# A change to a kernel

A Trainium2 kernel in raw Bass. Each change is traced through the code before it is run; then its result is given, and at the end why.

## The inputs

From the reference program:

~~~python
D_MODEL = 1024
BATCH = 1
SEQ = 256
DEPTH = 2
HEAD_DIM = 64
NSA_HEADS = 8
NSA_KV_GROUPS = 2
NSA_HPG = NSA_HEADS // NSA_KV_GROUPS
MOBA_HEADS = 8
CMP_STRIDE = 16
CMP_LEN = 2 * CMP_STRIDE
CMP_HIDDEN = 128
SEL_BLOCK = 64
SEL_TOPK = 16
WINDOW = 512
MOBA_BLOCK = 256
MOBA_TOPK = 3
Q_CHUNK = 128
ROPE_THETA = 10000.0
D_FF = -(-8 * D_MODEL // (3 * 256)) * 256
NEG = -1e30
FORCE_SCORE = 1e4
NSA_QW = NSA_HEADS * HEAD_DIM
NSA_KVW = NSA_KV_GROUPS * HEAD_DIM
NSA_GATEW = NSA_HEADS * 3
MOBA_W = MOBA_HEADS * HEAD_DIM
BRANCH_GATEW = 2 * D_MODEL
IN_SPLITS = (NSA_QW, NSA_KVW, NSA_KVW, NSA_KVW, NSA_KVW, NSA_KVW, NSA_KVW, NSA_GATEW, MOBA_W, MOBA_W, MOBA_W, BRANCH_GATEW)
IN_COLS = NSA_QW + 6 * NSA_KVW + NSA_GATEW + 3 * MOBA_W + BRANCH_GATEW
CHUNK = 64
Q_BLOCK = 128
MEM_LEN = 256
NORM_EPS = 1e-6
D_FF_2 = 2816
DIFF_HEADS = 4
DIFF_HEAD_DIM = 64
DIFF_V_DIM = 2 * DIFF_HEAD_DIM
SB_HEADS = 8
SB_HEAD_DIM = 64
A_QK_WIDTH = 2 * DIFF_HEADS * DIFF_HEAD_DIM
def setup_inputs(seed=0):
    out = dict(first_inputs(seed))
    for name, value in second_inputs(seed + 1).items():
        if name != "x":
            out[name + "_2"] = value
    return out
def setup_inputs(seed=0):
    import zlib
    import numpy as np
    out = dict(_drawn_inputs(seed))
    spreads = {}
    factors = {'norm_mix': 8.0,
     'norm_ffn': 5.013,
     'nsa_q_gain': 8.0,
     'nsa_k_gain': 8.0,
     'nsa_cmp_pe': 3.975,
     'moba_q_gain': 8.0,
     'moba_k_gain': 8.0,
     'ffn_norm_2': 3.946,
     'mix_norm_2': 3.044,
     'diff_q_norm_2': 7.067,
     'diff_k_norm_2': 7.668,
     'diff_subln_2': 7.844,
     'mla_q_norm_2': 8.0,
     'mla_kv_norm_2': 8.0,
     'mla_qk_norm_q_2': 8.0,
     'mla_qk_norm_k_2': 8.0,
     'xm_norm_2': 8.0,
     'xm_mem_norm_2': 8.0,
     'xm_q_norm_2': 8.0,
     'xm_k_norm_2': 8.0}
    for name, (base, spread) in spreads.items():
        noise = np.random.default_rng([zlib.crc32(name.encode()), seed]).standard_normal(out[name].shape)
        drawn = base * np.exp(spread * noise) if base else spread * noise
        out[name] = __import__('jax').numpy.asarray(drawn.astype(out[name].dtype))
    for name, factor in factors.items():
        out[name] = (out[name] * factor).astype(out[name].dtype)
    return out
~~~

## The kernel

This version passes the check below. Parts that the changes do not touch are left out, as marked.

~~~python
from contextlib import ExitStack
import numpy as np
import concourse.bass as bass
from concourse import mybir
ALU = mybir.AluOpType
ACT = mybir.ActivationFunctionType
AX = mybir.AxisListType
F32 = mybir.dt.float32
F32R = mybir.dt.float32r
I32 = mybir.dt.int32
BF16 = mybir.dt.bfloat16
P = 128
D, S, L = 1024, 256, 2
DC = D // P
TT = S // P
DFF = 2816
FC = DFF // P
HD = 64
# ... lines 19 to 22 left out
C_KC, C_VC, C_KS, C_VS, C_KW, C_VW, C_G, C_QB, C_KB, C_VB, C_BR = (
# ... lines 24 to 41 left out
ATT, FILL, SIDE, ROTATING = (0, 1), (2, 3), (6, 7), (0, 1, 2, 3, 4, 5)
# ... lines 43 to 46 left out
WARM_NORM, WARM_HEAD, WARM_FIRST = 30, 8, 22
# ... lines 48 to 50 left out
CONSTS = (("ident", 128), ("ones", 128), ("tri", 128), ("inv", 32), ("causal", 384),
# ... lines 52 to 68 left out
CONST_AT, N_CONST = offsets(CONSTS)
COL_AT, N_COL = offsets(COLS)
ROW_AT, N_ROW = offsets(ROWS)
class Tally:
    def __init__(self, sems, known):
        self.sems, self.known = sems, known
        self.count, self.marks, self.last, self.banks = {}, {}, {}, {}
    def sig(self, name, *keys, by=1):
        n = self.count[name] = self.count.get(name, 0) + by
        for key in keys:
            assert key not in self.marks, key
            self.marks[key] = (name, n)
        self.last[name.split("_")[0]] = (name, n)
        return self.sems(name), by
    def at(self, key):
        if self.known is None:
            return self.sems("dve_step"), 1
# ... lines 86 to 92 left out
def weight_panels(w):
    out = []
    def rows(a):
        return a.rearrange("(c p) n -> p c n", p=P)
    def group(name, g, a, c0, c1, deep=4):
        v = rows(a)
# ... lines 99 to 103 left out
    def wide(name, a, width, deep=4):
        for g, c in enumerate(range(0, a.shape[1], width)):
            group(name, g, a, c, min(c + width, a.shape[1]), deep)
    def between(first, stage, every, skip=2):
        groups = [key for l, i in ADA_GROUPS.get(stage, ()) for key in ((l, i, 0), (l, i, 1))]
        dense = out[first:]
        del out[first:]
        for n, panel in enumerate(dense):
            if n >= skip and (n - skip) % every == 0 and groups:
                l, i, half = groups.pop(0)
                src = rows(w["w_ada"][l])[:, 4 * half:4 * half + 4, 512 * i:512 * i + 512]
# ... lines 115 to 117 left out
    def ffn(f, gate, up, down):
        first = len(out)
        for i in range(FC // 2):
            for n in range(2):
                src = [rows(a)[:, 4 * n:4 * n + 4, 256 * i:256 * i + 256] for a in (gate, up)]
                out.append(((("up", f), i, n), "split", list(enumerate(src))))
        wide(("ffnout", f), down, 512, DOWN)
        between(first, ("ffn", f), 2, 3)
    for i in ADA_FIRST:
        for n in range(2):
            src = rows(w["w_ada"][0])[:, 4 * n:4 * n + 4, 512 * i:512 * i + 512]
# ... lines 129 to 131 left out
    for l in range(L):
        win = w["w_in"][l]
        for i in ORDER:
# ... lines 135 to 137 left out
            if i == 0:
                for kv, name in enumerate(("nsa_cmp_k_w1", "nsa_cmp_v_w1")):
                    for n in range(2):
                        src = rows(w[name][l])[:, CMP // 2 * n:CMP // 2 * n + CMP // 2, :]
# ... lines 142 to 151 left out
        wide(("wout", l), w["w_out"][l], 512)
        win_ffn = w["w_ffn_in"][l]
        ffn(l, win_ffn[:, 0:DFF], win_ffn[:, DFF:2 * DFF], w["w_ffn_out"][l])
    for l in range(L):
# ... lines 156 to 159 left out
        if l == 0:
            wide("abin", w["ab_w_in_2"][0], 512)
            wide(("xkv", 0), w["xm_w_kv_2"][0], 512)
            wide(("wout", 2), w["ab_w_out_2"][0], 512)
            wide(("xq", 0), w["xm_w_q_2"][0], 512)
            wide(("xkv", 1), w["xm_w_kv_2"][1], 512)
        else:
            wide("dq", w["mla_w_dq_2"][0], 512)
            after_dq = len(out)
            wide("dkv", w["mla_w_dkv_2"][0], 512)
# ... lines 170 to 176 left out
            wide(("wout", 3), w["mla_w_o_2"][0], 512)
            wide(("xq", 1), w["xm_w_q_2"][1], 512)
        wide(("wout", 4 + l), w["xm_w_o_2"][l], 512)
        half_ffn(1)
    return out
def build(nc, w, known):
    out_t = w["out"].rearrange("(c p) t -> p c t", p=P)
    panels = weight_panels(w)
    split_keys = [key for key, kind, _ in panels if kind == "split" and key[0] != "ukv"]
    split_no = {key: n for n, key in enumerate(split_keys)}
    panel_no = {key: n for n, (key, _, _) in enumerate(panels)}
    ring_keys = [key for key, kind, _ in panels if kind != "aside"]
    ring_no = {key: n for n, key in enumerate(ring_keys)}
    with ExitStack() as ctx:
        def sb(name, shape, dt=F32):
            return ctx.enter_context(nc.sbuf_tensor(name, shape, dt))
# ... lines 193 to 196 left out
            return made[name]
        tally = Tally(sems, known)
        sig, at, own = tally.sig, tally.at, tally.own
# ... lines 200 to 206 stand in the diff
        prob_t = scores_area[:, 3:5, :]
        sq = sb("sq", [P, 2, 512])
        rot = sb("rot", [P, 2, 512])
        tabs = sb("tabs", [P, 5, 2, TT, HD])
        const = sb("const", [P, N_CONST])
# ... lines 212 to 223 left out
        scol = sb("scol", [P, DC])
        gcol = sb("gcol", [P, DC])
# ... lines 226 to 230 left out
        wt = sb("wt", [P, TT, 32])
# ... lines 232 to 238 left out
        qk_gain = sb("qk_gain", [MQ, 1])
        subln_gain = sb("subln_gain", [P, 1])
        idle = sb("idle", [P, 512], BF16)
# ... lines 242 to 248 stand in the diff
        (y_mix,) = overlay(("y_mix", [P, 2, YL], F32R))
        _, y_ab = overlay(("gap4", [P, 6144], F32), ("y_ab", [P, 2, DC, S], F32R))
        _, y_x0, _, y_x1 = overlay(("gap5", [P, 8192], F32), ("y_x0", [P, 2, 4, S], F32R),
# ... lines 252 to 258 stand in the diff
        aux = sb("aux", [P, 4096])
        psum = ctx.enter_context(nc.psum_tensor("psum", [P, 8, 512], F32))
        def con(name, rows_=P):
            a = CONST_AT[name]
            return const[0:rows_, a:a + dict(CONSTS)[name]]
# ... lines 264 to 269 left out
        ident, ones, tri = con("ident"), con("ones"), con("tri")
# ... lines 271 to 273 left out
        def store(key, which, m):
            if key[0] == "ukv":
                area = ukv_even[:, which, :] if key[1] % 2 == 0 else ukv_odd[which]
                return area[:, 0:m]
            return parts[:, split_no[key] % SPLITS, which, 0:m]
        def store_before(key):
            if key[0] == "ukv":
                first = ((("ffnout", 4), 1, len(DOWN) - 1), ("dkv", 0, 1))
# ... lines 282 to 289 left out
        def aside(key):
            _, kv, half = key
            a = 1024 * (2 * kv + half)
            return aux[:, a:a + 1024].rearrange("p (r n) -> p r n", n=P)
        class Splits:
            def __init__(self, one, ada=None, first=0):
                self.one, self.ada, self.next = one, ada, first
            def until(self, key, ahead=0, **how):
# ... lines 298 to 303 left out
                while self.next <= last:
                    name, kind, _ = panels[self.next]
# ... lines 306 to 431 left out
        def gain_of(st, c):
            kind, n = st
            if kind == "cross":
                return col("xm_norm_2", DC * n + c)
            return col("ffn_norm_2" if kind == "ffn" else "mix_norm_2", DC * (n - 2) + c)
        def mem_gain(l, c):
            return col("xm_mem_norm_2", DC * l + c)
# ... lines 439 to 453 left out
        for l in range(L):
            for st, nxt in ((("mix", l), ("wout", l)), (("ffn", l), ("ffnout", l))):
                SEQ.append((st, prev))
                prev = nxt
        for l in range(L):
            for st, nxt in ((("ffn", 2 + 2 * l), ("ffnout", 2 + 2 * l)),
                            (("mix", 2 + l), ("wout", 2 + l)), (("cross", l), ("wout", 4 + l)),
                            (("ffn", 3 + 2 * l), ("ffnout", 3 + 2 * l))):
                SEQ.append((st, prev))
                prev = nxt
        before = dict(SEQ)
        after = {prev: st for st, prev in SEQ}
        after[prev] = None
# ... lines 467 to 470 left out
        def _(sp):
# ... lines 472 to 474 left out
            for n, (key, _, sources) in enumerate(panels):
                if key not in ring_no:
                    l = key[0][1]
                    if l:
                        sp.wait_ge(*at(("x", ("ffnout", l - 1), DC - 1)))
# ... lines 480 to 491 left out
                if key == (("win", 0), ORDER[0], 1):
                    for name, dst, src in (
                            ("rows", rowsb[:], w["rows"].broadcast_to([P, N_ROW])),
                            ("masks", const[:, N_FIRST:N_CONST], w["const"][:, N_FIRST:N_CONST]),
# ... lines 496 to 498 left out
            for c in range(DC):
# ... lines 500 to 503 left out
        def _(pool):
# ... lines 505 to 518 left out
            pool.wait_ge(*at("loaded rows"))
# ... lines 520 to 540 left out
        def _(act):
# ... lines 542 to 577 left out
            def norm(st, first, shift, g=0):
                prior = ("h", norm_order[-1], "last") if norm_order else None
                norm_order.append(st)
                stats(st, x, squares, DC, D, lambda c: x_ready(st, c), prior,
# ... lines 582 to 588 left out
                normed_hi(st, range(DC) if prior else range(4, DC), h, shift)
# ... lines 590 to 754 left out
            def first_block(l):
                norm(("mix", l), ("win", l), lambda c: adac[:, l, c:c + 1], ORDER[0])
                pieces = {0: [(0, 8, HD, "nq")], 1: [(C_KS - 512, 2, HD, "ks")],
# ... lines 758 to 805 left out
                for i in range(HEADS + LAG + 1):
                    if i == 2:
# ... lines 808 to 810 left out
                        for g in range(2):
                            r = slice(HD * g, HD * g + HD)
# ... lines 813 to 840 left out
                    for _ in range(UNITS):
                        next(more, None)
                for _ in more:
# ... lines 844 to 853 left out
            def ffn(f):
# ... lines 855 to 864 left out
                for i in range(FC + 2):
                    if i < FC - 1:
                        splits.until((("up", f), i // 2, 1), 1 + i % 2)
                    if i < FC:
                        act.wait_ge(*at(("full", ("ffn", f, i))))
                    if 2 <= i < FC:
# ... lines 871 to 874 left out
                    if i == FC - 1:
                        splits.until((("up", f), i // 2, 1), 2)
                    if 1 <= i <= FC:
# ... lines 878 to 882 left out
                    if i >= 2:
                        act.wait_ge(*at(("product", f, i - 2)))
                        run(hid_hl[:, 0, i - 2, :], piece[:, (i - 2) % 4, :], ACT.Copy,
                            "act_hidden", ("hidden hi", f, i - 2))
                    if i == FC + 1:
                        splits.until((("up", f), FC // 2 - 1, 1), 3)
                act.preload_act_table_set(EXP_LN)
                splits.until((("ffnout", f), 1, 5))
                if plain(after[("ffnout", f)]):
                    raw_inputs(after[("ffnout", f)])
            def diff_mixer():
# ... lines 894 to 913 left out
                for c in range(DC):
# ... lines 915 to 938 left out
                for i in range(len(heads) + LAG + 1):
# ... lines 940 to 954 left out
                    for _ in range(beside_diff(i)):
                        next(more, None)
                more = kv_beside(0)
                for i in range(11):
# ... lines 959 to 981 left out
                    if i == 2:
                        for t in range(TT):
                            act.wait_ge(*at(("subln squares", t)))
                            rsqrt(wt[:, t, 16:20], wt[:, t, 20:24], P, "act_rs", ("subln rs", t))
                    for _ in range(2):
# ... lines 987 to 992 left out
                for _ in more:
# ... lines 994 to 1186 left out
        def _(pe):
            holder, opened = {}, {}
            whole = {st for st, _ in SEQ}
            def open_bank(key, pool=ROTATING):
                bank = min(pool, key=lambda b: opened.get(b, -1))
                if bank in holder:
                    pe.wait_ge(*at(("free", holder[bank])))
                holder[bank], opened[bank] = key, len(tally.banks)
                tally.banks[key] = bank
                return psum[:, bank, :]
            def open_pair(key):
                first = min((0, 2, 4), key=lambda b: max(opened.get(b, -1), opened.get(b + 1, -1)))
                for bank in (first, first + 1):
                    if bank in holder:
                        pe.wait_ge(*at(("free", holder[bank])))
                    holder[bank], opened[bank] = key, len(tally.banks)
                tally.banks[key] = first
                return psum[:, first:first + 2, :]
            def early_stats(st):
                def product_of_sum():
                    b = open_bank(("stats", st))
                    pe.wait_ge(*at(("squares sum", st)))
                    pe.matmul(b[:, 0:S], ones, squares[:, 0, :], start=True, stop=False,
                              skip_group_check=True)
                return product_of_sum
            def warm(n, out=None):
                out = psum[:, 7, 256:512] if out is None else out
# ... lines 1214 to 1219 stand in the diff
                    pe.wait_ge(*at(("free", holder.pop(bank))))
                opened[bank] = len(tally.banks)
                warm(n, psum[:, bank, 0:256])
            def stats(st, sq_t, chunks, first=0, b=None):
                b = open_bank(("stats", st)) if b is None else b
                for c in range(first, chunks):
                    pe.wait_ge(*at(("squares", st, c)))
                    mm = pe.matmul(b[:, 0:S], ones, sq_t[:, c, :], start=c == 0,
                                   stop=c == DC - 1 or c == chunks - 1, skip_group_check=True)
                mm.then_inc(*sig("pe_stats", *([] if chunks < DC and first == 0 and st in whole
                                               else [("full", ("stats", st))])))
                return b
            def product(out, wt_hl, act_hl, start, stop, weights_still=True):
                for n, (a, b) in enumerate(((0, 0), (0, 1), (1, 0)) if weights_still else
                                           ((0, 0), (1, 0), (0, 1))):
                    left, right = ((wt_hl[a], act_hl[b]) if weights_still else
                                   (act_hl[b], wt_hl[a]))
                    mm = pe.matmul(out, left, right, start=start and n == 0, stop=stop and n == 2,
# ... lines 1238 to 1247 stand in the diff
                b = open_bank(key, pool)
                pe.wait_ge(*at(("ada acc", l, i)))
                for j in range(4):
# ... lines 1251 to 1253 left out
            def whole_of(steps):
                for _ in steps:
                    pass
            def advance(steps, n):
                for _ in range(n):
# ... lines 1259 to 1279 left out
            def tokens_steps(name, g, depths, width, pieces, src, ready=None, pool=ROTATING):
                banks = [[open_bank(job(t), pool) for t in range(TT)] for _, _, job in pieces]
                k0 = 0
                for n, depth in enumerate(depths):
# ... lines 1284 to 1286 left out
                    for k in range(depth):
                        if ready is not None:
                            pe.wait_ge(*at(ready(k0 + k)))
                        for i, (c0, c1, job) in enumerate(pieces):
                            for t in range(TT):
                                last = n == len(depths) - 1 and k == depth - 1
                                mm = product(banks[i][t][:, 0:c1 - c0],
                                             [a[:, k, c0:c1] for a in hl],
                                             [src[:, a, k0 + k, P * t:P * t + P] for a in range(2)],
                                             k0 + k == 0, last, weights_still=False)
                                done = k == depth - 1 and i == len(pieces) - 1 and t == TT - 1
                                keys = [("full", job(t))] * last + [("used", key)] * done
                                if keys:
                                    mm.then_inc(*sig("pe_tokens", *keys))
# ... lines 1301 to 1307 stand in the diff
                        banks[j] = open_pair(jobs[j]) if j < wide else open_bank(jobs[j], pool)
                    return banks[j]
                if not wide and not lazy:
                    for j in range(len(jobs)):
                        bank_of(j)
# ... lines 1313 to 1315 left out
                k0 = 0
                for n, depth in enumerate(depths):
# ... lines 1318 to 1321 left out
                    if (wide or lazy) and (ready is None or name[0] == "ffnout"):
                        order.sort(key=lambda km: km[1] // 2)
                    if (apart or mid is not None) and n == len(depths) - 1:
                        order.sort(key=lambda km: km[1])
                    seen = -1
                    for k, m in order:
                        if mid is not None and n == len(depths) - 1 and (k, m) == (0, 2):
                            mid()
                        if ready is not None and k > seen:
                            pe.wait_ge(*at(ready(k0 + k)))
                            seen = k
                        c = P * m if name[0] != "up" else 256 * (m % 2) + P * (m // 2)
# ... lines 1334 to 1340 stand in the diff
                                         [src[:, a, k0 + k, :] for a in range(2)],
                                         k0 + k == 0 and m % 2 == 0, last)
                        done = k == depth - 1 and m == 2 * len(jobs) - 1
                        keys = ([("full", jobs[m // 2])] * (last and m % 2 == 1) +
# ... lines 1345 to 1349 left out
                    k0 += depth
            def plain_out(st, depths, src, ready=None, then=None, between=None):
                for g in range(2):
                    jobs = [(st, 2 * g + i) for i in range(2)]
# ... lines 1354 to 1360 stand in the diff
                                 else None, apart=g == 1)
                    if g == 0 and st[0] == "wout":
                        advance(steps, 4)
                        warm_in(SIDE, 16)
                    whole_of(steps)
                if then is not None:
                    stats(then, squares, DC, 4, psum[:, tally.banks[("stats", then)], :])
                    warm(WARM_NORM if then[0] != "cross" else 0)
            def transposes(job, inputs, ready=(), pool=ROTATING, idles=0):
                b = open_bank(job, pool)
                warm(idles, b[:, 0:256])
# ... lines 1372 to 1374 left out
                for a in inputs:
# ... lines 1376 to 1379 left out
                    mm = pe.transpose(b[0:m, at_col:at_col + n], a, ident[0:n, 0:n])
# ... lines 1381 to 1383 left out
            def open_outs(st, banks):
                for bank in banks:
                    open_bank(("out", st, bank), (bank,))
            def head_steps(heads, scores_need=None, weighted_need=None):
                base = n_att[0]
                n_att[0] += len(heads)
                def scores(i):
                    head = heads[i]
                    job = ("scores", head["st"], head["i"])
                    for key in (scores_need or {}).get(i, ()):
# ... lines 1394 to 1399 left out
                def turn(i):
# ... lines 1401 to 1404 left out
                    for t, (a, c) in enumerate(spans(head["mask"])):
                        pe.wait_ge(*at(("probs", *job[1:], t)))
                        for o in range(a, c, P):
                            mm = pe.transpose(b[:, o:o + P], buf[:, o:o + P], ident)
                    mm.then_inc(*sig("pe_turned", ("full", job)))
                def weighted(i):
                    head = heads[i]
                    pe.wait_ge(*at(("copied", ("turn", head["st"], head["i"]))))
                    keys, banks = (weighted_need or {}).get(i, ((), ()))
                    for key in keys:
                        pe.wait_ge(*at(key))
                    if banks:
                        open_outs(head["st"], banks)
                    for t, (a, c) in enumerate(spans(head["mask"])):
                        for n, o in enumerate(range(a, c, P)):
                            mm = pe.matmul(head["o"][t], prob_t[:, (base + i) % 2, o:o + P],
                                           head["v"][n], start=n == 0, stop=o == c - P)
                    mm.then_inc(*sig("pe_out", ("pv", base + i), *(
                        [("attended", head["st"])] if head["last"] else [])))
# ... lines 1424 to 1429 stand in the diff
                                            [(0, 512, lambda t, i=i: (("win", l, i), t))], h,
                                            pool=FILL)
                for i in range(4):
                    yield from features_steps(("gbr", l), i, (4, 4), 512,
# ... lines 1434 to 1462 left out
            def row_of(i):
                key = ("ada row", 0, i)
                b = open_bank(key, (BANKS + i,))
                for half in range(2):
# ... lines 1467 to 1470 left out
                    for c in range(4):
                        n = 4 * half + c
                        mm = pe.matmul(b[0:1, :], scol[:, n:n + 1], v[:, c, :], start=n == 0,
                                       stop=n == DC - 1)
                    mm.then_inc(*sig("pe_ada", ("released", panel),
                                     *([("full", key)] if half else [])))
                warm(WARM_HEAD)
# ... lines 1478 to 1482 left out
                mm.then_inc(*sig("pe_ada", ("full", ("ada", 0, i))))
            def first_block(l):
                st = ("mix", l)
# ... lines 1486 to 1492 stand in the diff
                def win(i):
                    n = EDGES[i + 1] - EDGES[i]
                    return tokens_steps(("win", l), i, (4, 4), n,
                                        [(0, n, lambda t, i=i: (("win", l, i), t))], h,
                                        (lambda k: ("h", st, k)) if i == ORDER[0] else None)
                steps = win(1)
                if l == 0:
# ... lines 1500 to 1506 stand in the diff
                for kv in range(2):
                    c = C_KC + P * kv
                    transposes(("tr blk", l, kv),
# ... lines 1510 to 1514 left out
                for _ in range(DC):
# ... lines 1516 to 1542 left out
                pending = list(ADA_GROUPS.get(st, ()))
# ... lines 1544 to 1550 left out
                def compressed_scores(t):
# ... lines 1552 to 1555 left out
                    b = psum[:, tally.banks[job], :]
# ... lines 1557 to 1561 left out
                for i in range(HEADS + LAG + 1):
# ... lines 1563 to 1580 left out
                    if i == 5:
                        pe.wait_ge(*at(("cmp weights", l)))
                        b = open_bank(("cmp turn", l), SIDE)
                        for t in range(TT):
                            mm = pe.transpose(b[:, P * t:P * t + P],
                                              cmp_s[:, t, :, :].rearrange("p m n -> p (m n)"),
                                              ident)
# ... lines 1588 to 1626 left out
                plain_out(("wout", l), (4, 4), h, lambda k: ("merged", l, k), ("ffn", l))
            def ffn(f):
                st = ("ffn", f)
                pending = list(ADA_GROUPS.get(st, ()))
# ... lines 1631 to 1637 stand in the diff
                    whole_of(steps)
                    if pending and i >= 2 and i % 2 == 0:
                        ada_cols(*pending.pop(0), SIDE)
                def two_more():
                    for group in pending[0:2]:
                        ada_cols(*group, SIDE)
                nxt = after[("ffnout", f)]
                plain_out(("ffnout", f), DOWN, hid_hl,
# ... lines 1646 to 1654 left out
            def mixer_out(l, name, src, ready):
# ... lines 1656 to 1661 left out
                features_out(("wout", 2 + l), 1, (4, 4), 512, jobs[2:4], src, apart=True)
# ... lines 1663 to 1668 left out
            def diff_mixer():
# ... lines 1670 to 1675 left out
                def abin(i, ready=None, pool=ROTATING):
# ... lines 1677 to 1700 left out
                warm_in(ATT, 6)
# ... lines 1702 to 1724 left out
                for i in range(11):
                    if i < 8:
                        b = open_bank(("z", i), ATT if i < 2 else stick)
                        r = slice(HD * (i % 2), HD * (i % 2) + HD)
# ... lines 1729 to 1742 left out
                    if i >= 3:
                        n = i - 3
                        wbuf = prob_t[:, n % 2, 0:384]
                        if n == 7:
                            warm_in(stick, 6)
# ... lines 1748 to 1761 left out
                warm_in(stick, WARM_HEAD)
                mixer_out(0, "diff", y_ab, [("y", "stick")])
            def mla_mixer():
                st = ("mix", 3)
                steps = features_steps("dq", 0, (4, 4), 512, [("dq", 0), ("dq", 1)], h,
                                       lambda k: ("h", st, k), apart=True,
# ... lines 1768 to 1771 left out
                def up_q(i, pool=ROTATING):
# ... lines 1773 to 1775 left out
                def up_kv(i, pool=ROTATING):
# ... lines 1777 to 1795 left out
                turn_in(1, 0, ROTATING)
# ... lines 1797 to 1835 left out
            def latents_and_rotated(between):
                latents, rotated = open_bank(("dkv", 0)), open_bank("krope t")
                for n in range(2):
# ... lines 1839 to 1841 left out
                    for k in range(4):
# ... lines 1843 to 1846 left out
                        for m in range(2):
                            mm = product(latents[:, S * m:S * m + S],
                                         [a[:, k, P * m:P * m + P] for a in hl], moving,
                                         c == 0 and m == 0, c == DC - 1)
                        if c == DC - 1:
                            mm.then_inc(*sig("pe_features", ("full", ("dkv", 0))))
                        mm = product(rotated[0:MR, 0:S], [a[:, k, 256:288] for a in hl], moving,
                                     c == 0, c == DC - 1)
                        keys = ([("full", "krope t")] * (c == DC - 1) + [("used", key)] * (k == 3))
                        if keys:
                            mm.then_inc(*sig("pe_features", *keys))
            def cross(l):
                st = ("cross", l)
                steps = features_steps(("xq", l), 0, (4, 4), 512, [(("xq", l), j) for j in range(2)],
                                       h, lambda k: ("h", st, k), apart=True,
# ... lines 1862 to 1888 left out
                for i in range(4 + LAG + 1):
                    if l == 1 and i == 3:
                        warm_in(FILL, 6)
                    if i < 4:
                        scores(i)
                    if l == 1 and i == 1:
                        warm_in(FILL, WARM_HEAD)
                    if i == 0:
                        q_stats(1)
                        if l == 1:
                            warm_in(FILL, WARM_HEAD)
# ... lines 1900 to 1919 left out
                features_out(("wout", 4 + l), 1, (4,), 512, jobs[2:4], y_x[l], apart=True)
# ... lines 1921 to 1929 left out
        def _(dve):
            def tt(out, a, b, op, name="dve_step", *keys):
                dve.tensor_tensor(out, a, b, op).then_inc(*sig(name, *keys))
            def ts(out, a, s1, s2, op0, op1, name="dve_step", *keys):
# ... lines 1934 to 1937 left out
            def stt(out, a, s, b, op0, op1, name="dve_step", *keys, **kw):
# ... lines 1939 to 1951 left out
            def split(key, hi_too=False):
# ... lines 1953 to 1957 left out
                if key in dve_makes_hi:
                    dve.wait_ge(*at(("panel", key)))
                    dve.wait_ge(*at(("used", store_before(key))))
                    dve.tensor_copy(hi, src).then_inc(*sig("dve_step"))
# ... lines 1962 to 1966 left out
            def ada_add(key):
                _, l, i, half = key
# ... lines 1969 to 1981 left out
            def norm(st, chunks, gain, dst, src, shift, first, g=0, vectors=None):
# ... lines 1983 to 1996 left out
                for c in range(chunks + 1):
                    apart = vectors is not None and c == 4
                    if c:
                        settle()
                    if apart:
# ... lines 2002 to 2006 left out
                    if c >= 1 and not apart:
# ... lines 2008 to 2030 left out
            def column_rstd(key, i, width, times=None):
# ... lines 2032 to 2037 left out
                if scaled:
                    tt(vcol[:], src, rcol[:, times, :], ALU.mult, "dve_freed", ("free", job))
                    settle()
                    tt(vcol[:], vcol[:], rcol[:, times, :], ALU.mult, "dve_step",
# ... lines 2042 to 2050 left out
                stt(r, t, 1.5, r, ALU.add, ALU.mult, "dve_step", *([] if scaled else done))
                settle()
                if scaled:
                    tt(r, r, rcol[:, times, :], ALU.mult, "dve_step", *done)
# ... lines 2055 to 2133 left out
            def x_update(st, gate, depth, take=()):
# ... lines 2135 to 2141 left out
                for q in range(4):
# ... lines 2143 to 2154 left out
                    if q == 1 and st[0] == "ffnout":
                        splits.until((st, 0, depth - 1), 2)
                    wide = st[0] == "ffnout" and q < 2
                    if wide:
# ... lines 2159 to 2164 left out
                    for m in range(2):
                        c = 2 * q + m
                        keys = [("x", st, c)] + [("free", job)] * m
                        src = (pair_of(job, 0)[:, m, :] if wide else
# ... lines 2169 to 2182 left out
                                     (("win", n), ORDER[0], 0))
                if plain(nxt):
                    dve.wait_ge(*at(("squares", nxt, DC - 1)))
                    for n in (4, 2, 1):
# ... lines 2187 to 2192 stand in the diff
                settle()
                dve.wait_ge(*at("loaded pos"))
                dve.tensor_copy(pos[:, :], pos_i[:, :]).then_inc(*sig("dve_step"))
                dve.wait_ge(*at("loaded const"))
# ... lines 2197 to 2201 left out
                dve.tensor_copy(ang, cyc).then_inc(*sig("dve_step"))
# ... lines 2203 to 2223 left out
                ts(red, red, pi, -pi, ALU.min, ALU.max, "dve_step", "angles")
# ... lines 2225 to 2228 left out
            def adaptive(l, sc, name, c0=0, c1=DC):
                settle()
                a = COL_AT[name] + DC * l
# ... lines 2232 to 2234 left out
            def first_block(l):
# ... lines 2236 to 2249 left out
                norm(st, DC, lambda c: gcol[:, c:c + 1], h, x, lambda c: adac[:, l, c:c + 1],
# ... lines 2251 to 2254 left out
                for name, i, _, c, n, tab in heads_of(l):
# ... lines 2256 to 2264 left out
                def blocks():
                    dve.memset(hid_k, 0.0).then_inc(*sig("dve_step"))
                    dve.memset(hid_v, 0.0).then_inc(*sig("dve_step", ("pads", l)))
# ... lines 2268 to 2283 left out
                for i in ORDER:
                    splits.until((("win", l), i, 1), 2 if i < 3 else 1)
                    ks = [head_sums(n, HD) for t in range(TT) for _, _, n, _ in per[i]]
# ... lines 2287 to 2327 left out
                def moba_out(p, pv):
                    dve.wait_ge(*at(("pv", pv)))
                    settle()
                    dve.reciprocal(wt[:, :, 4 * p:4 * p + 4],
                                   sums[:, 4 * p:4 * p + 4, :].rearrange("p h t -> p t h")).then_inc(
                        *sig("dve_step"))
                    settle()
                    for t in range(TT):
                        bank = 4 + 2 * p + t
                        tt(y[:, 1, t, S * p:S * p + S].rearrange("p (h d) -> p h d", d=HD),
                           psum[:, bank, 0:S].rearrange("p (h d) -> p h d", d=HD),
                           over(wt[:, t, 4 * p:4 * p + 4], 4, HD), ALU.mult, "dve_y",
                           ("free", ("out", ("moba", l), bank)),
                           *([("y", ("moba", l, p))] if t else []))
                def branch(b, kind):
# ... lines 2343 to 2345 left out
                    wv = wt[:, :, 0:8]
                    settle()
                    dve.reciprocal(wv, sm).then_inc(*sig("dve_step"))
# ... lines 2349 to 2351 left out
                    for t in range(TT):
# ... lines 2353 to 2355 left out
                        tt(out, acc, over(wt[:, t, 0:8], 8, HD), ALU.mult, "dve_freed",
# ... lines 2357 to 2360 left out
                def compressed_weights():
                    dve.wait_ge(*at(("cmp probs", l)))
                    dve.tensor_reduce(wt[:, 1, 0:16], flat, AX.X, ALU.add).then_inc(
                        *sig("dve_step"))
# ... lines 2365 to 2369 left out
                    dve.reciprocal(wt[:, 1, 0:16], wt[:, 1, 0:16]).then_inc(*sig("dve_step"))
                    settle()
                    dve.wait_ge(*at(("nsa gates", l)))
                    tt(wt[:, 1, 0:16].rearrange("p (t h) -> p t h", t=TT),
                       wt[:, 1, 0:16].rearrange("p (t h) -> p t h", t=TT),
                       gate[:, :, :, 0], ALU.mult)
                    settle()
                    tt(flat, flat, over(wt[:, 1, 0:16], 16, 16), ALU.mult, "dve_step",
# ... lines 2378 to 2381 left out
                pending = list(ADA_GROUPS.get(st, ()))
                for i in range(HEADS + LAG + 1):
# ... lines 2384 to 2391 left out
                    if i:
                        for _ in range(UNITS):
                            next(more, None)
                    if i == 0:
                        dve.memset(kc_t, 0.0).then_inc(*sig("dve_step", ("kc zeros", l)))
# ... lines 2397 to 2408 left out
                    if i == 3:
# ... lines 2410 to 2419 left out
                        dve.tensor_reduce(wt[:, 0, 0:16], flat, AX.X, ALU.max).then_inc(
                            *sig("dve_step"))
                        settle()
                        tt(flat, flat, over(wt[:, 0, 0:16], 16, 16), ALU.subtract, "dve_step",
# ... lines 2424 to 2447 left out
                for _ in more:
# ... lines 2449 to 2480 left out
            def gated(f, i, times=None):
                if i < FC:
                    job, out = ("ffn", f, i), both[:, i % 2, :, :]
                    if i < FC - 1:
# ... lines 2485 to 2499 left out
                    if times is not None and i >= 2:
                        settle()
                        tt(out, out, times, ALU.mult, "dve_step", ("sum", f, i))
                    if i == FC - 1:
                        splits.until((("up", f), i // 2, 1), 2)
                if 1 <= i <= FC:
                    j = i - 1
                    dve.wait_ge(*at(("silu", f, j)))
                    tt(piece[:, j % 4, :], sq[:, j % 2, 0:S], both[:, j % 2, 1, :], ALU.mult,
                       "dve_step", ("product", f, j))
                if i >= 2:
                    j = i - 2
                    dve.wait_ge(*at(("hidden hi", f, j)))
                    tt(hid_hl[:, 1, j, :], piece[:, j % 4, :], hid_hl[:, 0, j, :].bitcast(F32),
                       ALU.subtract, "dve_hidden", ("hidden", f, j))
            later = []
            def ffn(f):
                st = ("ffn", f)
                adaptive(f, 32, "norm_ffn")
                norm(st, DC, lambda c: gcol[:, c:c + 1], h, x,
                     lambda c: adac[:, f, 24 + c:25 + c], ("up", f))
                pending = list(ADA_GROUPS.get(st, ()))
                for i in range(FC + 2):
# ... lines 2523 to 2527 left out
                x_update(("ffnout", f), lambda c: adac[:, f, 40 + c:41 + c], 6, take=pending[0:2])
                later.extend(pending[2:])
            def plain_ffn(f):
# ... lines 2531 to 2540 left out
                for i in range(FC + 2):
                    gated(f, i, rstd[:].unsqueeze(1).broadcast_to([P, 2, S]))
                x_update(("ffnout", f), lambda c: 0.5, 6)
# ... lines 2544 to 2558 left out
            def diff_mixer():
# ... lines 2560 to 2564 left out
                dve.tensor_reduce(lam[:, 0:2], rot[:, 0, 0:2 * HD].rearrange(
                    "p (i d) -> p i d", i=2), AX.X, ALU.add).then_inc(*sig("dve_step", "lambda dots"))
                tt(rot[0:1, 1, 0:HD], row("mla_qk_norm_q_2", MQ)[0:1, 0:HD],
                   row("mla_qk_norm_k_2", MQ)[0:1, 0:HD], ALU.mult)
                dve.tensor_copy(rot[0:1, 1, HD:MQ], ones[0:1, 0:MR]).then_inc(
                    *sig("dve_step", "qk gain row"))
# ... lines 2571 to 2590 left out
                def mem_sum():
                    dve.wait_ge(*at(("squares", "mem", DC - 1)))
# ... lines 2593 to 2629 left out
                dve.reciprocal(wt[:, :, 0:8], sums[:, 0:8, :].rearrange("p h t -> p t h")).then_inc(
# ... lines 2631 to 2647 left out
                def difference_sums():
                    for t, (one, two) in enumerate(maps):
                        dve.wait_ge(*at(("difference squares", t)))
                        dve.tensor_reduce(wt[:, t, 20:24], two, AX.X, ALU.add).then_inc(
                            *sig("dve_step", ("subln squares", t)))
                def difference_normed(t):
                    one, two = maps[t]
# ... lines 2655 to 2719 left out
            def mla_mixer():
# ... lines 2721 to 2829 left out
                def part_out(i, pv):
                    dve.wait_ge(*at(("pv", pv)))
                    settle()
                    dve.reciprocal(wt[:, :, 8 * i:8 * i + 8], sums[:, 8 * i:8 * i + 8, :].rearrange(
                        "p h t -> p t h")).then_inc(*sig("dve_step"))
# ... lines 2835 to 2886 left out
            def cross(l):
# ... lines 2888 to 2912 left out
                def pair_out(j, pv):
                    dve.wait_ge(*at(("pv", pv)))
                    settle()
                    dve.reciprocal(wt[:, :, 2 * j:2 * j + 2], sums[:, 2 * j:2 * j + 2, :].rearrange(
                        "p h t -> p t h")).then_inc(*sig("dve_step"))
# ... lines 2918 to 2984 left out
    for name, width in (("", HD), ("r", MR)):
# ... lines 2986 to 3013 left out
    for _ in range(2):
# ... lines 3015 to 3023 left out
~~~

## The check

Each version is built for the chip and then run in the instruction-level simulator with its race detector on. The run must end, and the outputs must be finite and agree with the reference within bounds. A version can fail by a data race, a semaphore race, a deadlock, NaN or inf, wrong values, a read of memory that it has not written, or a refusal by the build. The simulator fills memory that was never written with NaN and refuses most reads of bytes that still belong to an earlier tile.

## Change 1, to the kernel above

~~~diff
--- before.py
+++ after.py
@@ -200,7 +200,8 @@
         ring = sb("ring", [P, RAWS, SLOT])
         parts = sb("parts", [P, SPLITS, 2, SLOT], F32R)
         x = sb("x", [P, DC, S])
-        h = sb("h", [P, 2, DC, S], F32R)
+        h_pairs = sb("h", [P, DC, 2, S], F32R)
+        h = h_pairs.rearrange("p c a s -> p a c s")
         y = sb("y", [P, 2, TT, 512])
         scores_area = sb("scores_area", [P, 5, 512])
         shifted = scores_area[:, 0:3, :]
@@ -242,7 +243,9 @@
         def overlay(*tensors):
             with ExitStack() as stack:
                 return [stack.enter_context(nc.sbuf_tensor(*t)) for t in tensors]
-        _, hid_hl = overlay(("gap1", [P, 6144], F32), ("hid_hl", [P, 2, FC, S], F32R))
+        _, hid_hl = overlay(("gap1", [P, 6144], F32), ("hid_hl", [P, FC, 2, S], F32R))
+        hid_pairs = hid_hl
+        hid_hl = hid_pairs.rearrange("p c a s -> p a c s")
         _, lat_hl, _, mem_hl = overlay(("gap2", [P, 6144], F32), ("lat_hl", [P, 2, 6, S], F32R),
                                        ("gap3", [P, 5120], F32),
                                        ("mem_hl", [P, 2, DC, S], F32R))
@@ -252,7 +255,8 @@
                                    ("gap6", [P, 2048], F32), ("y_x1", [P, 2, 4, S], F32R))
         y_x = (y_x0, y_x1)
         _, ukv_even = overlay(("gap7", [P, 16384], F32), ("ukv_even", [P, 2, UKV], F32R))
-        ukv_odd = [h[:, 0, 4 * i:4 * i + 4, :].rearrange("p c s -> p (c s)") for i in range(2)]
+        ukv_odd = [h_pairs[:, 2 * i:2 * i + 2, :, :].rearrange("p c a s -> p (c a s)")
+                   for i in range(2)]
         y_mix = y_mix[:, :, 0:DC * S].rearrange("p a (c s) -> p a c s", s=S)
         tok = sb("tok", [P, 6144])
         feat = sb("feat", [P, 8192])
@@ -1214,6 +1218,27 @@
                 for _ in range(n):
                     pe.matmul(out, idle[:, 0:P], idle[:, 0:out.shape[1]], start=True,
                               stop=True, skip_group_check=True)
+            probe = hid_pairs[:, 0:4, :, :].rearrange("p c a s -> p (c a s)")
+            def streams(n, pieces=1, width=512, bank=7):
+                for _ in range(n):
+                    if pieces == 1:
+                        pe.matmul(psum[:, bank, 0:width], probe[:, 1536:1664], probe[:, 0:width],
+                                  start=True, stop=True, skip_group_check=True)
+                    else:
+                        pe.matmul(psum[:, bank, :].rearrange("p (a s) -> p a s", a=2),
+                                  probe[:, 1536:1664],
+                                  probe[:, 0:1536].rearrange("p (a s) -> p a s", a=2)[:, :, 0:S],
+                                  start=True, stop=True, skip_group_check=True)
+            def halves(n, rows, banks):
+                for _ in range(n):
+                    for i in range(2):
+                        r = slice(HD * i, HD * i + HD)
+                        if rows:
+                            pe.matmul(psum[:, banks[i], 0:S], ident[r, :], const[r, 0:S],
+                                      start=True, stop=True, skip_group_check=True)
+                        else:
+                            pe.matmul(psum[r, banks[i], 0:S], ident[:, 0:HD], const[:, 0:S],
+                                      start=True, stop=True, skip_group_check=True)
             def warm_in(pool, n):
                 bank = min(pool, key=lambda b: opened.get(b, -1))
                 if bank in holder:
@@ -1238,10 +1263,10 @@
                                    skip_group_check=True)
                 return mm
             def wide_product(bank, wt_hl, act, start, stop):
-                pe.matmul(bank[:, 0:S], wt_hl[1], act[:, 0, :], start=start, stop=False,
+                pe.matmul(bank[:, 0:S], wt_hl[1], act[:, 0:S], start=start, stop=False,
                           skip_group_check=True)
-                return pe.matmul(bank.rearrange("p (a s) -> p a s", a=2), wt_hl[0], act,
-                                 start=False, stop=stop, skip_group_check=True)
+                return pe.matmul(bank, wt_hl[0], act, start=False, stop=stop,
+                                 skip_group_check=True)
             def ada_cols(l, i, pool=ROTATING):
                 key = ("ada", l, i)
                 acc = ada_acc(l, i)
@@ -1301,7 +1326,7 @@
                         yield
                     k0 += depth
             def features_steps(name, g, depths, width, jobs, src, ready=None, before_last=None,
-                               pool=ROTATING, apart=False, wide=0, lazy=False):
+                               pool=ROTATING, apart=False, wide=0, lazy=False, pairs=None):
                 banks = {}
                 def bank_of(j):
                     if j not in banks:
@@ -1334,7 +1359,8 @@
                         last = n == len(depths) - 1 and k == depth - 1
                         wt = [a[:, k, c:c + P] for a in hl]
                         if m // 2 < wide:
-                            mm = wide_product(bank_of(m // 2)[:, m % 2, :], wt, src[:, :, k0 + k, :],
+                            mm = wide_product(bank_of(m // 2)[:, m % 2, :], wt,
+                                              pairs[:, k0 + k, :, :].rearrange("p a s -> p (a s)"),
                                               k0 + k == 0, last)
                         else:
                             mm = product(bank_of(m // 2)[:, S * (m % 2):S * (m % 2) + S], wt,
@@ -1354,7 +1380,7 @@
                     if g == 1 and between is not None:
                         between()
                     steps = features_steps(st, g, depths, 512, jobs, src,
-                                 wide=(2, 0)[g] if st[0] == "ffnout" else 0,
+                                 wide=(2, 0)[g] if st[0] == "ffnout" else 0, pairs=hid_pairs,
                                  lazy=st[0] == "ffnout",
                                  ready=ready if g == 0 else None, before_last=
                                  (lambda: early_stats(then)) if g == 1 and then is not None
@@ -1424,6 +1450,10 @@
                 return scores, turn, weighted
             pe.wait_ge(*at("loaded const"))
             pe.wait_ge(*at("idle set"))
+            warm(8)
+            streams(8)
+            streams(6, 2)
+            halves(3, True, (6, 7))
             def beside(l):
                 for i in (4, 5):
                     yield from tokens_steps(("win", l), i, (4, 4), 512,
@@ -1486,7 +1516,13 @@
                 if l == 0:
                     stats(st, squares, 4)
                     stats(st, squares, DC, 4, psum[:, tally.banks[("stats", st)], :])
-                    warm(WARM_FIRST)
+                    warm(2)
+                    for _ in range(5):
+                        streams(1, 1, 256)
+                        streams(1)
+                    for _ in range(4):
+                        streams(1, 1, 256)
+                        streams(1, 2)
                     ada_cols(0, 2, (BANKS + 2,))
                     for i in range(2):
                         row_of(i)
@@ -1500,7 +1536,11 @@
                     advance(steps, 3)
                     ada_cols(0, 3, (BANKS + 3,))
                     advance(steps, 1)
-                    warm_in(ROTATING, 28)
+                    bank = min(ROTATING, key=lambda b: opened.get(b, -1))
+                    warm_in(ROTATING, 4)
+                    halves(3, True, (bank, 7))
+                    halves(3, False, (bank, bank))
+                    warm(4, psum[:, bank, 0:256])
                 whole_of(steps)
                 steps = win(0)
                 advance(steps, 4)
@@ -1631,7 +1671,8 @@
                 for i in range(FC // 2):
                     steps = features_steps(("up", f), i, (4, 4), 512,
                                            [("ffn", f, 2 * i + j) for j in range(2)], h,
-                                           (lambda k: ("h", st, k)) if i == 0 else None, wide=2 if i else 0)
+                                           (lambda k: ("h", st, k)) if i == 0 else None, wide=2 if i else 0,
+                                           pairs=h_pairs)
                     if i == 0 and plain(st):
                         advance(steps, 6)
                         row_stats(st)
@@ -2187,6 +2228,8 @@
                         settle()
                         tt(squares[:, 0:n, :], squares[:, 0:n, :], squares[:, n:2 * n, :], ALU.add,
                            "dve_sum", *([("squares sum", nxt)] if n == 1 else []))
+            dve.memset(hid_pairs[:, 0:4, :, :].rearrange("p c a s -> p (c a s)"), 0.0).then_inc(
+                *sig("dve_step"))
             dve.memset(idle[:], 0.0).then_inc(*sig("dve_step", "idle set"))
             def angles():
                 dve.memset(pos[:], 0.0).then_inc(*sig("dve_step"))
~~~

### Trace

1. Hunks in order.
   - `h` becomes `h_pairs` [P, DC, 2, S] with a permuted view `h`.
   - `hid_hl` gets the same treatment (`hid_pairs`).
   - `ukv_odd` moves to `h_pairs[:, 2i:2i+2]`.
   - New PE helpers: `probe` (first 2048 elements of `hid_pairs`), `streams` (bank 7 by default) and `halves` (two banks).
   - `wide_product` reads one flat 512-wide moving operand.
   - `features_steps` gains `pairs`, passed by `plain_out` and `ffn`.
   - Start-up PE matmuls are added after `"idle set"`.
   - `warm(WARM_FIRST)` (22) becomes a mix of `warm` and `streams`.
   - `warm_in(ROTATING, 28)` becomes `warm_in(ROTATING, 4)`, two `halves` calls and a `warm`.
   - DVE gains a memset of the probe bytes.

2. Layout of `h` and `hid_hl`. Sizes are unchanged: 8·2·256 = 4096 and 22·2·256 = 11264 elements. `h[:, a, c, :]` still names the same logical 256 values with unit step, and `hid_hl[:, 0, i - 2, :]` resolves to `hid_pairs[:, i-2, 0, :]`. Writers and the narrow `product` index through the views, so both sides move together. This closes for the printed accesses.

3. `wide_product`. Before, the moving operand was `src[:, :, k, :]`, two runs of 256 placed 2048 elements apart for `h` (5632 for `hid_hl`). Now `pairs[:, k0 + k, :, :].rearrange("p a s -> p (a s)")` is one run of 512, hi in 0:256 and lo in 256:512.
   - The first matmul uses `wt_hl[1]` with `act[:, 0:S]`, which is hi. The second uses `wt_hl[0]` on both. The bank's columns 0:256 and 256:512 receive the same products as before.
   - 512 fp32 columns fill exactly one bank.
   - At k = 0 `start` is set on the first matmul. Columns 256:512 have clear bits and are overwritten, as before.
   - `pairs` is `h_pairs` when `src` is `h`, and `hid_pairs` for `ffnout`. For `wout`, `wide` is 0, so `pairs` is not read. This closes.

4. `ukv_odd`. Each area is 2·2·256 = 1024 elements, as the old four chunks of 256 were. The old pair covered the hi plane of chunks 0..7; the new pair covers both planes of chunks 0..3. `store_before` names `("dkv", 0, 1)`, the panel of the last four chunks, so PE's reads of every `h` chunk for `dkv` precede it. Whether another use of the lo plane of chunks 0..3 is live then lies in omitted MLA lines; no printed line shows one.

5. Who writes `probe` first? `dve.memset(hid_pairs[:, 0:4...], 0.0)` adds one to `dve_step`, followed by the `idle` memset marked `"idle set"`. PE executes `pe.wait_ge(*at("idle set"))`, a higher count on the same semaphore. VectorE is a strict FIFO, so that count includes the probe memset. The stationary slice 1536:1664 and moving slice 0:512 lie within 2048. For `pieces=2`, `0:1536` splits as 2 × 768 and 256 of each are taken, so the last element is 1023. Every byte is written.

6. Do the probe bytes change owner before the later `streams`? `gap1` is 6144 floats, as `tok` is, so `hid_hl` starts at `feat`, and the probe is `feat[:, 0:2048]`. Feature results written there from the `win` products come after PE's streams, since those products are issued later on PE and matmuls complete in program order. Whether `angles` uses `feat` as scratch is in left-out lines; nothing printed says so.

7. Start-up banks. `warm(8)` and `streams` write bank 7; `halves(3, True, (6, 7))` writes 6 and 7. No bank has been opened, so no other engine reads them. The operands `ident[r, :]` and `const[r, 0:S]` are columns 0:256 of the constants, covered by `"loaded const"`. The row tiles start at partitions 0 and 64 with K = 64 and go to different banks. This respects the PSUM page of the Trainium skill, which forbids different row tiles in one bank at once.

8. The first block, first replacement. `warm(2)`, nine `streams(1, 1, 256)`, five `streams(1)` and four `streams(1, 2)` all write bank 7 before `ada_cols(0, 2, (BANKS + 2,))`. The printed order shows only the stats bank opened here, and that comes from ROTATING, banks 0..5. No holder of bank 7 is visible yet. This closes.

9. The second replacement. The sequence is `advance(steps, 3)`, `ada_cols(0, 3, (BANKS + 3,))`, `advance(steps, 1)`, `warm_in(ROTATING, 4)`, then `halves(3, True, (bank, 7))`. `bank` is computed by the same `min` as inside `warm_in`, whose wait on `("free", ...)` covers that bank. Bank 7 gets no wait and no holder test. Question: is bank 7 held?
   - `BANKS` is defined in a left-out line. `row_of(0)` and `row_of(1)` open `BANKS + 0` and `BANKS + 1`; columns for groups 2 and 3 use `BANKS + 2` and `BANKS + 3`.
   - With `BANKS` = 4 these are 4, 5, 6 and 7. That fits the passing order: `warm(WARM_HEAD)` writes bank 7 inside `row_of`, while only 4, 5 and 6 are open, and after `ada_cols(0, 3, ...)` the warming leaves bank 7 for a ROTATING bank. The rotating choice is then also easy: stats 0, `win(1)` 1 and 2, warm 3.
   - With `BANKS` = 2 bank 7 would be idle, and the plain `warm(28)` would have served. The value 4 is therefore the likelier reading, though not proved.

10. Following `BANKS` = 4. The four columns of group 3 are in bank 7, and another engine must copy them out before `("free", ("ada", 0, 3))`. Does any wait on PE between `ada_cols` and `halves` imply that copy?
   - `advance(steps, 1)` takes the fourth depth step, which waits for `("h", st, 3)`.
   - The DVE `norm` has `apart = vectors is not None and c == 4`, and `adaptive` takes `c0, c1`. So the second half of the gain is prepared separately, after chunk 3. Groups 2 and 3 are 512 columns each, chunks 0..3 and 4..7 of one vector, so chunk 3 does not need group 3.
   - `warm_in` waits on at most the chosen rotating bank's release, not bank 7's.
   - Nothing printed orders the column read before the `halves` write to bank 7 columns 0:256.

11. The consequence. PE writes bank 7 on all partitions (M = 128) while VectorE or ScalarE may read it. The PSUM page states that a TensorE write and another engine's access in one bank and quadrant collide, even at disjoint columns, and that nothing arbitrates. Here the written columns 0:256 may also cover the group's columns, so a late reader would see identity products in place of modulation values. A race detector meets the unordered pair first.

12. Remaining places. `halves(3, False, (bank, bank))` uses full rows and column tiles at partitions 0 and 64 in one bank, which is allowed. `warm(4, psum[:, bank, 0:256])` stays in that rotating bank, and later openings by PE are in queue order. SBUF size is unchanged.

13. Weighing. The layout change traces clean. The one new access without a guard is bank 7 in `halves(3, True, (bank, 7))`, after group 3's columns were put in `BANKS + 3`. If that is bank 7, the unordered pair exists on every schedule. The hidden constant leaves a real chance of a pass; the forecast is a data race on that PSUM bank.

Verdict before the run: it fails with a data race (chance of passing: 36 in 100).

### Result

The version was refused by the build.

~~~text
AssertionError: memset: ap has dtype dt.float32r, which MEMSET cannot write (the compiler back end fails NEFF generation with NCC_IXCG864, an ISA check); memset a float32 bitcast of the access pattern instead, ap.bitcast(dt.float32), which fills it with the constant's float32 bits (a float32r matmul truncates the low 12 mantissa bits of whatever the tile holds)
  line 3064, in kernel: known = build(nc, w, known)
  line 1970, in build: @block.vector
  line 2231, in _: dve.memset(hid_pairs[:, 0:4, :, :].rearrange("p c a s -> p (c a s)"), 0.0).then_inc(
~~~

## Trying a fix

The message refuses a MEMSET whose output access pattern has dtype `float32r`. Line 2231 is the new `dve.memset(hid_pairs[:, 0:4, :, :]...)`; lines 1970 and 3064 are the enclosing VectorE block and the call of `build`. The change allocates `hid_hl` as `[P, FC, 2, S], F32R` and names it `hid_pairs`. Slicing and `rearrange` keep that dtype, so the memset carries it to the instruction check. The memset itself set the fault off, not the new layout. The repair can hand the memset the same 2048 elements as float32. The bitcast belongs on this output alone: PE must still read `probe` as F32R. The other printed memsets, on `idle`, `pos`, `hid_k`, `hid_v` and `kc_t`, were in the passing version. Zero has the same bits in both dtypes.

~~~diff
--- before.py
+++ after.py
@@ -2229,6 +2229,6 @@
                         tt(squares[:, 0:n, :], squares[:, 0:n, :], squares[:, n:2 * n, :], ALU.add,
                            "dve_sum", *([("squares sum", nxt)] if n == 1 else []))
-            dve.memset(hid_pairs[:, 0:4, :, :].rearrange("p c a s -> p (c a s)"), 0.0).then_inc(
-                *sig("dve_step"))
+            dve.memset(hid_pairs[:, 0:4, :, :].rearrange("p c a s -> p (c a s)").bitcast(F32),
+                       0.0).then_inc(*sig("dve_step"))
             dve.memset(idle[:], 0.0).then_inc(*sig("dve_step", "idle set"))
             def angles():
~~~

The output becomes float32 over the same bytes, a form the message recommends, and the semaphore count and SBUF total stay as they were. `idle set` still covers the memset. The refusal may have hidden later faults: `halves` writes bank 7 with no wait, which races if `BANKS` is 4, and left-out start-up code may use the probe bytes as scratch while `streams` reads them. Both rest on unprinted lines, so a pass is only somewhat likelier than not. Chance of passing: 57 in 100.

The patched version failed with a data race.

~~~text
PsumBankConflict: PSUM bank conflict (core 0): DVE READ(psum) and the earlier PE WRITE(psum) both use PSUM bank 7, partitions 0-31, and nothing orders them: the earlier instruction is PE instruction #136 and engine DVE is only synchronized with PE instructions through #122. Two engines may not access one 2048-byte PSUM bank within the same 32-partition quadrant at the same time, reads included and whether or not their bytes overlap (here partitions 0-127 on PE and 0-127 on DVE): the bank is one single-ported RAM per partition and the hardware does not arbitrate. On trn2 the NEFF runs to completion and NRT reports TRAINIUM_NC_ERROR_TYPE_PSUM_COLLISION (NRT_EXEC_COMPLETED_WITH_ERR, code 1004), a colliding read can return corrupted data and a colliding Activation or DVE write is mostly dropped; measured for every pairing of a PE write, an Activation read or write and a DVE read or write in one block, clean across quadrants and across banks. Order the two with a semaphore wait, or put them on different banks. (neuron-cc's scheduler fences such pairs, in a pass concourse does not run; Til
~~~

### A second try, on top of the first

The first fault is gone: the build passed, and a fault it had hidden shows. The message, cut at its end, has DVE read PSUM bank 7 while ordered only with PE through #122; the unordered PE write is #136. With likely counts for omitted loops, #122 ends `ada_cols(0, 3, (BANKS + 3,))`. One advance adds six products and `warm_in` four, so `halves(3, True, (bank, 7))` starts at #133, its second bank-7 write being #136. That line set off the fault: `BANKS + 3` is then likely bank 7, still holding group 3, whose read follows no wait on `halves`. The repair needs another second bank whose reader has finished. The stats bank serves: its result precedes chunk 3 of `h`, already awaited. Waiting for group 3's release might involve later DVE work.

~~~diff
--- before.py
+++ after.py
@@ -1539,5 +1539,6 @@
                     bank = min(ROTATING, key=lambda b: opened.get(b, -1))
                     warm_in(ROTATING, 4)
-                    halves(3, True, (bank, 7))
+                    pe.wait_ge(*at(("free", ("stats", st))))
+                    halves(3, True, (bank, tally.banks[("stats", st)]))
                     halves(3, False, (bank, bank))
                     warm(4, psum[:, bank, 0:256])
~~~

The explicit wait orders the reader of the statistics before the new writes, and bank 7 keeps group 3 untouched. The holder and `opened` tables stay unchanged, so later bank choices do not move; a later opening follows in PE queue order. The row tiles need distinct banks, which holds if the rotating choice is likely bank 3 and the statistics are in bank 0. A missing release mark or scratch use of the probe bytes remains possible. Chance of passing: 82 in 100.

The patched version passed the check.

The last run confirms that both faults are gone from the check; the patched version was not run on a chip. The patch cures them and gives up bank 7 as the second target of these `halves`, adding one wait. The first cure held alone. `BANKS + 3` as bank 7, the split of the instruction numbers and the choice of bank 3 remain guesses at left-out lines. The "six products" of the second try are six matmuls: that advance makes two `product` calls of three matmuls each.

## Why change 1 failed

The rule for the first fault comes from the build: a MEMSET output may not be float32r. Before the change, no printed memset had such an output. The rule for the second is in the Trainium skill's PSUM page: a TensorE write and a VectorE read of one bank and quadrant need an order between them. The old `warm_in(ROTATING, 28)` wrote only a bank whose release it had awaited where it was held.

On a chip. The build refuses this version, so no program exists and nothing reaches a chip.

The trace in hindsight. Step 5 quoted `dve.memset(hid_pairs[:, 0:4...], 0.0)` and checked only its order and extent. It never asked for the operand's dtype, though `F32R` stands in the overlay line of the same diff. The printed kernel shows the bitcast habit in `hid_hl[:, 0, j, :].bitcast(F32)`, a prompt to ask. The rule itself is stated by the message.

Steps 9 to 11 argued for an unordered pair on bank 7. The first run of the failing version could not show it, because the build stopped first; the first try's run did, with a DVE read and a PE write of bank 7 that nothing orders. The last patch replaces that one bank, adds the wait on the statistics' release, and passes. The forecast of a data race was therefore right about the second fault and missed the one that came before it.

Step 8 closed bank 7 on "No holder of bank 7 is visible yet", an absence. Its conclusion was not contradicted by the passing run.

To carry over. When a change adds a memset of a tile, read the tile's dtype at its declaration: a memset may not write through a float32r access pattern, `.bitcast(F32)` is a form the message recommends instead, and slicing or `rearrange` does not change the dtype. When it adds a warming matmul, ask who still reads that PSUM bank, and which wait orders the reader before the write.
